# A change to a kernel

A Trainium2 kernel in raw Bass. Each change is traced through the code before it is run; then its result is given, and at the end why.

## The inputs

From the reference program:

~~~python
D_MODEL = 1024
BATCH = 1
SEQ = 512
DEPTH = 2
ROPE_THETA = 500000.0
NORM_EPS = 1e-6
Q_BLOCK = 128
MLA_HEADS = 8
MLA_NOPE_DIM = 64
MLA_ROPE_DIM = 32
MLA_QK_DIM = MLA_NOPE_DIM + MLA_ROPE_DIM
MLA_V_DIM = 64
MLA_Q_RANK = 384
MLA_KV_RANK = 256
CONV_CH = 512
CONV_WIDTH = 31
NSA_HEADS = 8
NSA_KV_GROUPS = 2
NSA_HEAD_DIM = 64
NSA_ROPE_DIM = NSA_HEAD_DIM // 4
NSA_N_BRANCH = 3
CMP_BLOCK = 32
CMP_STRIDE = 16
CMP_HIDDEN = 128
SLC_BLOCK = 64
SLC_TOP_N = 16
WINDOW = 512
NSA_Q_BLOCK = 64
FORCED_BLOCK_SCORE = 1e6
N_MIXERS = 3
D_FF = 4 * D_MODEL
IN_SPLITS = (
    MLA_Q_RANK,
    MLA_KV_RANK,
    MLA_ROPE_DIM,
    2 * CONV_CH,
    NSA_HEADS * NSA_HEAD_DIM,
    2 * NSA_N_BRANCH * NSA_KV_GROUPS * NSA_HEAD_DIM,
    NSA_N_BRANCH * NSA_HEADS,
    N_MIXERS * D_MODEL,
)
D_IN = sum(IN_SPLITS)
SPLIT_IDX = tuple(int(v) for v in np.cumsum(IN_SPLITS)[:-1])
CHUNK = 64
HEAD_DIM = 64
H_SPARSE = 8
H_FOX = 8
H_IDX = 8
D_IDX = 64
TOPK_MAX = 256
D_FF_2 = 2816
def setup_inputs(seed=0):
    out = dict(first_inputs(seed))
    for name, value in second_inputs(seed + 1).items():
        if name != "x":
            out[name + "_2"] = value
    return out
def setup_inputs(seed=0):
    import zlib
    import numpy as np
    out = dict(_drawn_inputs(seed))
    spreads = {}
    factors = {'g_mix': 6.67,
     'g_cq': 8.0,
     'g_ckv': 8.0,
     'g_q_mla': 8.0,
     'g_k_mla': 8.0,
     'b_glu': 8.0,
     'b_dw': 8.0,
     'g_conv_ln': 7.523,
     'b_conv_ln': 8.0,
     'b_conv_out': 8.0,
     'pe_cmp_k': 8.0,
     'pe_cmp_v': 4.383,
     'g_q_nsa': 8.0,
     'g_k_nsa': 8.0,
     'g_ffn': 3.004,
     'mod_b_2': 3.553,
     'norm1_g_2': 5.742,
     'norm2_g_2': 4.446,
     'conv_b_2': 8.0,
     'final_g_2': 2.706}
    for name, (base, spread) in spreads.items():
        noise = np.random.default_rng([zlib.crc32(name.encode()), seed]).standard_normal(out[name].shape)
        drawn = base * np.exp(spread * noise) if base else spread * noise
        out[name] = jnp.asarray(drawn.astype(out[name].dtype))
    for name, factor in factors.items():
        out[name] = (out[name] * factor).astype(out[name].dtype)
    return out
~~~

## The kernel

This version passes the check below. Parts that the changes do not touch are left out, as marked.

~~~python
from contextlib import ExitStack, contextmanager, nullcontext
import numpy as np
import concourse.bass as bass
from concourse import mybir
F32 = mybir.dt.float32
F32R = mybir.dt.float32r
BF16 = mybir.dt.bfloat16
I32 = mybir.dt.int32
ALU = mybir.AluOpType
ACT = mybir.ActivationFunctionType
AX = mybir.AxisListType.X
P = 128
# ... lines 13 to 15 left out
KD = D // P
# ... lines 17 to 30 left out
CHUNK = 8 * P
# ... lines 32 to 116 left out
def slab(m, c):
    return m.ring[:, c % RING, :]
def load_ahead(sp, m, c, done, j):
    sp.wait_ge(done, j)
    sp.dma_start(slab(m, c), m.wstream[chunk_flat(m, c) + RING]).then_inc(m.landed[c % RING], 16)
def load_ahead_loop(sp, m, base, done, iters, body, beside=None):
    with loop(sp, iters) as i:
        for j in range(body):
# ... lines 125 to 127 left out
            sp.dma_start(slab(m, base + j), m.wstream[m.layer * m.per_layer + i * body + (m.stream_base + base + j + RING)])\
                .then_inc(m.landed[(base + j) % RING], 16)
def weights_hi(act, m, base, i, j, body, chunk_done, hi_ready):
    if isinstance(i, int) and i == 0 and j == 0 and m.high_made == chunk_flat(m, base):
        act.sem_inc(hi_ready, 1)
        return
    wait_chunk(act, m, base + j, i, body)
    if j:
        act.wait_ge(chunk_done, i * body + j)
    m.nc.scalar.activation(m.w_hi[:, j % 2, :], slab(m, base + j), ACT.Copy).then_inc(hi_ready, 1)
def high_ahead(act, m, base, count, chunk_done=None):
    wait_chunk(act, m, base + count)
    if chunk_done:
        act.wait_ge(chunk_done, count + count % 2)
    m.nc.scalar.activation(m.w_hi[:, 0, :], slab(m, base + count), ACT.Copy)
    m.high_made = chunk_flat(m, base + count)
def weights_lo(pool, m, base, i, j, body, hi_ready, lo_ready):
    pool.wait_ge(hi_ready, i * body + j + 1)
    m.nc.gpsimd.tensor_tensor(m.w_lo[:, j % 2, :], slab(m, base + j), m.w_hi[:, j % 2, :].bitcast(F32), ALU.subtract)\
        .then_inc(lo_ready, 1)
def weights_lo_loop(pool, m, base, hi_ready, lo_ready, iters, body):
    with loop(pool, iters) as i:
        for j in range(body):
            weights_lo(pool, m, base, i, j, body, hi_ready, lo_ready)
def split_hi(m, k, tile):
    return m.nc.scalar.activation(m.a_hi[:, k, :], tile, ACT.Copy)
def split_lo(m, k, tile):
    return m.nc.vector.tensor_tensor(m.a_lo[:, k, :], tile, m.a_hi[:, k, :].bitcast(F32), ALU.subtract)
def split_source_hi(act, m, source, make, made, src_hi):
    for k in range(KD):
        if make:
            act.wait_ge(made, k + 1)
        if make and make[1]:
            m.nc.scalar.activation(m.a_hi[:, k, :], source(k), ACT.Identity, bias=make[1](k)).then_inc(src_hi, 1)
        else:
            split_hi(m, k, source(k)).then_inc(src_hi, 1)
def split_source_lo(dve, m, source, make, made, src_hi, src_lo):
    if make:
        for k in range(KD):
            make[0](k).then_inc(made, 1)
    for k in range(KD):
        dve.wait_ge(src_hi, k + 1)
        if make and make[1]:
            m.nc.vector.scalar_tensor_tensor(m.a_lo[:, k, :], source(k), make[1](k), m.a_hi[:, k, :].bitcast(F32), ALU.add, ALU.subtract)\
                .then_inc(src_lo, 1)
        else:
            split_lo(m, k, source(k)).then_inc(src_lo, 1)
def unit_tile(w, u):
    return w[:, u * P:(u + 1) * P]
def split_products(pe, m, base, i, j, body, bank, hi_ready, lo_ready, fresh=None):
    w_hi, w_lo = m.w_hi[:, j % 2, :], m.w_lo[:, j % 2, :]
    hi_hi, hi_lo, lo_hi = (w_hi, m.a_hi, hi_ready), (w_hi, m.a_lo, None), (w_lo, m.a_hi, lo_ready)
    order = (hi_hi, lo_hi, hi_lo) if fresh else (hi_hi, hi_lo, lo_hi)
    for p, (w, a, ready) in enumerate(order):
        if ready:
            pe.wait_ge(ready, i * body + j + 1)
        for k in range(KD):
            if fresh and p != 1:
                pe.wait_ge(fresh[p // 2], k + 1)
            mm = m.nc.tensor.matmul(bank, unit_tile(w, k), a[:, k, :], start=(p == 0 and k == 0), stop=(p == 2 and k == KD - 1))
    return mm
def turn_tile(m, dve, tile, buffer, mask, sems, n):
    shuffled, cos_done, sin_done = sems
    nc = m.nc
    nc.vector.stream_shuffle(buffer, tile, mask).then_inc(shuffled, 1)
    nc.vector.tensor_tensor(tile, tile, m.con("cos_n", T), ALU.mult).then_inc(cos_done, 1)
    dve.wait_ge(shuffled, n + 1)
    nc.vector.tensor_tensor(buffer, buffer, m.con("sin_n", T), ALU.mult).then_inc(sin_done, 1)
    dve.wait_ge(cos_done, n + 1)
    dve.wait_ge(sin_done, n + 1)
    nc.vector.tensor_tensor(tile, tile, buffer, ALU.add)
class Beside:
    NAMES = "fill_done fill_hi fill_lo fill_out"
    def __init__(self, m, base, outs, bank, sems):
        self.m, self.base, self.outs, self.count, self.bank = m, base, outs, len(outs), m.ps[:, bank, :]
        self.done, self.hi_ready, self.lo_ready, self.out = sems
    def begin(self, pe):
        pe.sem_inc(self.done, 1)
    def load(self, sp, j):
        if j < self.count:
            load_ahead(sp, self.m, self.base + j, self.lo_ready, 2 * j + 2)
# ... lines 209 to 220 stand in the diff
        if j < self.count:
            m = self.m
            if p == 0:
                pe.wait_ge(self.hi_ready, j + 1)
                if j:
                    pe.wait_ge(self.out, j)
            if p == 2:
                pe.wait_ge(self.lo_ready, 2 * j + 2)
            w, a = ((m.w_hi, m.a_hi), (m.w_hi, m.a_lo), (m.w_lo, m.a_hi))[p]
            for k in range(KD):
                mm = m.nc.tensor.matmul(self.bank, unit_tile(w[:, j % 2, :], k), a[:, k, :], start=(p == 0 and k == 0),
                                        stop=(p == 2 and k == KD - 1))
            if p == 2:
                mm.then_inc(self.done, 1)
    def ahead(self, act):
        high_ahead(act, self.m, self.base, self.count, self.done)
    def copy_out(self, act, j):
        if j < self.count:
            act.wait_ge(self.done, j + 2)
            self.m.nc.scalar.activation(self.outs[j], self.bank, ACT.Copy).then_inc(self.out, 1)
CONV_OPS = CCH * (TAPS + 1)
def conv_taps(m, dve, tapped, first, begin, end):
    nc = m.nc
    w = m.param("w_dw", CCH * TAPS).rearrange("p (c w) -> p c w", c=CCH)
    for n in range(begin, end):
        c, k = divmod(n, TAPS + 1)
        out, source = (m.conv[:, c, :], m.conv_other)[k % 2], m.conv_in[:, c, k:k + T]
        back = 1 if k == TAPS else 2
        if n - back >= first:
            dve.wait_ge(tapped, n - back - first + 1)
        if k == TAPS:
            nc.vector.tensor_tensor(m.conv[:, c, :], m.conv[:, c, :], m.conv_other, ALU.add).then_inc(tapped, 1)
        elif k == 0:
            nc.vector.tensor_scalar(out, source, w[:, c, 0:1], m.param("b_dw", 4)[:, c:c + 1], ALU.mult, ALU.add).then_inc(tapped, 1)
        elif k == 1:
            nc.vector.tensor_scalar(out, source, w[:, c, 1:2], None, ALU.mult).then_inc(tapped, 1)
        else:
            nc.vector.scalar_tensor_tensor(out, source, w[:, c, k:k + 1], out, ALU.mult, ALU.add).then_inc(tapped, 1)
TAPS_RAW, TAPS_MISC, TAPS_CMP, TAPS_MLA, TAPS_ATT = 60, 72, 88, 104, 120
def linear_stage(m, base, iters, body, evac, source=None, make=None, post=None, extra="", dve_side=None,
                 sync_side=None, pool_side=None, squares=False, beside=None, tail=None):
    assert body % RING == 0
    with stage(m, "chunk_done hi_ready lo_ready made src_hi src_lo act_evac dve_evac " + extra) as (block, (
            chunk_done, hi_ready, lo_ready, made, src_hi, src_lo, act_evac, dve_evac, *side)):
        counters = {"act": act_evac, "dve": dve_evac}
        if squares:
            squared, added = side[0:2]
        sq = m.p.rearrange("p (k t) -> p k t", t=T)
        mine = {e: [g for g in range(body) if evac[g][0] == e] for e in ("act", "dve")}
        @block.sync
        def _(sp):
            load_ahead_loop(sp, m, base, lo_ready, iters, body,
                            beside=sync_side and (lambda i, j: sync_side(sp, i, j, *side)))
        @block.gpsimd
        def _(pool):
            if pool_side:
                for j in range(body):
                    weights_lo(pool, m, base, 0, j, body, hi_ready, lo_ready)
                    pool.wait_ge(lo_ready, j + 1)
                    pool_side(pool, j, *side)
            else:
                weights_lo_loop(pool, m, base, hi_ready, lo_ready, iters, body)
        @block.tensor
        def _(pe):
            pe.sem_inc(chunk_done, 1)
            with loop(pe, iters) as i:
                for g in range(body):
                    who = evac[g][0]
                    pe.wait_ge(counters[who], i * len(mine[who]) + mine[who].index(g) + 1)
                    split_products(pe, m, base, i, g, body, m.ps[:, g, :], hi_ready, lo_ready,
                                   (src_hi, src_lo) if source and g == 0 else None).then_inc(chunk_done, 1)
            if tail:
                pe.wait_ge(dve_evac, len(mine["dve"]) + 1)
                tail[0](pe, *side)
        @block.scalar
        def _(act):
            weights_hi(act, m, base, 0, 0, body, chunk_done, hi_ready)
            if source:
                split_source_hi(act, m, source, make, made, src_hi)
            if mine["act"]:
# ... lines 301 to 343 left out
def down_stage(m, base, blocks, update, run=None):
# ... lines 345 to 351 left out
    with stage(m, "chunk_done hi_ready lo_ready src_hi src_lo mod_added updated squared added") as (block, (
            chunk_done, hi_ready, lo_ready, src_hi, src_lo, mod_added, updated, squared, added)):
        @block.sync
        def _(sp):
            def load(i, j, mod):
# ... lines 357 to 360 left out
                sp.dma_start(slab(m, base + j), m.wstream[m.layer * m.per_layer + i * 4 + (m.stream_base + base + j + RING)])\
# ... lines 362 to 369 left out
            for j in range(2 * rest):
                sp.wait_ge(lo_ready, turns * 4 + j + 1)
                sp.dma_start(slab(m, base + j), m.wstream[chunk_flat(m, base + turns * 4 + j) + RING])\
# ... lines 373 to 378 left out
        def products(pe, i, h, first, last):
            for half in range(2):
                j = 2 * h + half
                pe.wait_ge(hi_ready, i * 4 + j + 1)
                passes = ((m.w_hi, m.a_hi, src_hi), (m.w_hi, m.a_lo, src_lo), (m.w_lo, m.a_hi, None))
# ... lines 384 to 543 left out
def stacked_keys(m, pool, high, low, source, half, cut):
# ... lines 545 to 547 left out
    for n in (half, 64 - half):
        in_turn(pool, cut, m.nc.gpsimd.tensor_tensor(m.r(low)[n:n + 64, :], rows, m.r(high)[half:half + 64, :].bitcast(F32), ALU.subtract))
def attention_stage(m, nb, terms, values, biases, weights, out, add=False, gates=(), base=0, taps=None):
    nc = m.nc
    NU = NH * nb
    prob, pt, low, side = m.prob, m.pt_hi, m.pt_lo, m.o_side
    mx, sums, rinv = m.small[:, 0:8], m.small[:, 8:16], m.small[:, 16:24]
    with stage(m, "scores maxed exped inverted scaled transposed hi_out lo_out pv_done side_out half_out o_out tapped "
                  + Beside.NAMES) as (block, (
            scores, maxed, exped, inverted, scaled, transposed, hi_out, lo_out, pv_done, side_out, half_out, o_out, tapped, *side_sems)):
        fill = Beside(m, base, gates, 7, side_sems)
# ... lines 559 to 569 left out
        def _(pe):
# ... lines 571 to 580 left out
                            nc.tensor.matmul(o, q[:, qt * P:(qt + 1) * P], k[:, 0:w], start=(n_ == 0), stop=False)
                        mm = nc.tensor.matmul(o[:, c0:w], m.ident_bf, bias, start=False, stop=True)
                    mm.then_inc(scores, 1)
            def turn(u):
                pe.wait_ge(scaled, u + 1)
                for g, (bank, parts) in enumerate(PT_BANKS):
                    if u:
                        pe.wait_ge(lo_out, 3 * u - 2 + g)
                    for kt, c in parts:
                        for qt in range(kt, TT):
                            at = PROB_AT[qt] + kt * P
                            mm = nc.tensor.transpose(m.ps[:, bank, c + (qt - kt) * P:c + (qt - kt + 1) * P],
                                                     prob[:, u % 2, at:at + P], m.ident)
                    mm.then_inc(transposed, 1)
            def product(u):
                j, b = divmod(u, nb)
                if b == 0 and j:
                    pe.wait_ge(o_out, j)
                for p, (part, ready) in enumerate(((pt, hi_out), (low, lo_out))):
                    pe.wait_ge(ready, 3 * u + 3)
                    for kt in range(TT):
                        mm = nc.tensor.matmul(m.ps[:, 6, kt * P:T], values(j, b, kt),
                                              m.r(part)[:, PT_AT[kt]:PT_AT[kt] + T - kt * P],
                                              start=(b == 0 and p == 0 and kt == 0), stop=(b == nb - 1 and p == 1 and kt == TT - 1))
                mm.then_inc(pv_done, 1)
            fill.begin(pe)
            if early:
                fill.product(pe, 0)
            score(0)
            for u in range(NU):
                if u + 1 < NU:
                    score(u + 1)
                if u:
                    product(u - 1)
                fill.product(pe, u + early)
                turn(u)
            product(NU - 1)
        def heads_out(u):
            for v in ((u - 1,) if u < NU else (NU - 1,)):
                j, b = divmod(v, nb)
                if v >= 0 and b == nb - 1:
                    yield j, v
        @block.vector
        def _(dve):
            def rowmax(u):
                for g, (bank, parts) in enumerate(SCORE_BANKS):
                    dve.wait_ge(scores, 3 * u + g + 1)
                    for qt, c in parts:
                        r = nc.vector.tensor_reduce(mx[:, 4 * (u % 2) + qt:4 * (u % 2) + qt + 1],
                                                    m.ps[:, bank, c:c + P * (qt + 1)], AX, ALU.max, negate=True)
                    r.then_inc(maxed, 1)
            def invert(u):
                j, b = divmod(u, nb)
                s = 4 * (u % 2)
                dve.wait_ge(exped, 3 * u + 3)
                if u >= 2:
                    dve.wait_ge(scaled, u - 1)
                w = weights(j, b)
                nc.vector.reciprocal(rinv[:, s:s + 4], sums[:, s:s + 4]).then_inc(inverted, 1)
                if w is not None:
                    dve.wait_ge(inverted, 2 * u + 1)
                    nc.vector.tensor_tensor(rinv[:, s:s + 4], rinv[:, s:s + 4], w, ALU.mult).then_inc(inverted, 1)
            def lows(u):
                for g, (bank, parts) in enumerate(PT_BANKS):
                    at, w = PT_SPAN[bank]
                    dve.wait_ge(hi_out, 3 * u + g + 1)
                    nc.vector.tensor_tensor(m.r(low)[:, at:at + w], m.ps[:, bank, 0:w], m.r(pt)[:, at:at + w].bitcast(F32), ALU.subtract)\
                        .then_inc(lo_out, 1)
            def finish(u):
                for j, v in heads_out(u):
                    o = out(j // 2)[rows(j), :]
                    product = m.ps[rows(j), 6, :]
                    if add:
                        dve.wait_ge(pv_done, v + 1)
                        nc.vector.tensor_tensor(o, o, product, ALU.add).then_inc(half_out, 1)
                        dve.wait_ge(half_out, j + 1)
                        dve.wait_ge(side_out, j + 1)
                        nc.vector.tensor_tensor(o, o, side[rows(j), :], ALU.add).then_inc(o_out, 1)
                    else:
                        dve.wait_ge(side_out, j + 1)
# ... lines 661 to 666 stand in the diff
                    if taps:
                        conv_taps(m, dve, tapped, taps, taps + 2 * u, taps + 2 * u + 1)
                    invert(u + 1)
                finish(u)
# ... lines 671 to 676 stand in the diff
            def exps(u):
                if u >= 2:
                    act.wait_ge(transposed, 3 * (u - 1))
                for g, (bank, parts) in enumerate(SCORE_BANKS):
                    act.wait_ge(maxed, 3 * u + g + 1)
                    for qt, c in parts:
                        s = 4 * (u % 2) + qt
                        a = nc.scalar.activation(prob[:, u % 2, PROB_AT[qt]:PROB_AT[qt] + P * (qt + 1)], m.ps[:, bank, c:c + P * (qt + 1)],
                                                 ACT.Exp, bias=mx[:, s:s + 1], accum_out=sums[:, s:s + 1])
                    a.then_inc(exped, 1)
            def finish(u):
                for j, v in heads_out(u):
                    act.wait_ge(pv_done, v + 1)
                    nc.scalar.activation(side[rows(j), :], m.ps[other(j), 6, :], ACT.Copy).then_inc(side_out, 1)
            fill.high(act, 0)
            exps(0)
            for u in range(NU):
                if u + 1 < NU:
                    exps(u + 1)
                if u == 0:
                    fill.high(act, 1)
                finish(u)
                for g, (bank, parts) in enumerate(PT_BANKS):
                    at, w = PT_SPAN[bank]
                    act.wait_ge(transposed, 3 * u + g + 1)
                    if u:
                        act.wait_ge(pv_done, u)
                    nc.scalar.activation(m.r(pt)[:, at:at + w], m.ps[:, bank, 0:w], ACT.Copy).then_inc(hi_out, 1)
                if u % 3 == 2 - early:
                    fill.copy_out(act, u // 3)
                    fill.high(act, u // 3 + 2)
            finish(NU)
            fill.ahead(act)
        @block.gpsimd
        def _(pool):
            for u in range(NU):
                j, b = divmod(u, nb)
                s = 4 * (u % 2)
                pool.wait_ge(inverted, (u + 1) * (1 if weights(j, b) is None else 2))
                for qt in range(TT):
# ... lines 717 to 724 stand in the diff
    with stage(m, "chunk_done hi_ready lo_ready src_hi src_lo gated added unparked mod_added mod_summed") as (block, (
            chunk_done, hi_ready, lo_ready, src_hi, src_lo, gated, added, unparked, mod_added, mod_summed)):
        later = REST_MERGE if modulate else ()
        @block.sync
        def _(sp):
            for j in range(4 * NB):
                for n in later[j:j + 1]:
                    load_modulation(m, sp, n, REST_MERGE[0], mod_added)
                load_ahead(sp, m, base + j, lo_ready, j + 1)
                if parked and j == 9:
                    sp.wait_ge(src_lo, 4 * NB)
                    sp.dma_start(m.x, m.parked).then_inc(unparked, 16)
            if parked:
                sp.wait_ge(unparked, 16)
        @block.gpsimd
        def _(pool):
            weights_lo_loop(pool, m, base, hi_ready, lo_ready, NB, 4)
        @block.tensor
        def _(pe):
            pe.sem_inc(chunk_done, 1)
            for b in range(NB):
                for j in range(4):
                    if b:
                        pe.wait_ge(gated, 8 * (b - 1) + 2 * j + 2)
                    pe.wait_ge(hi_ready, 4 * b + j + 1)
                    passes = ((m.w_hi, m.a_hi, src_hi), (m.w_hi, m.a_lo, src_lo), (m.w_lo, m.a_hi, None))
                    for p, (w, a, ready) in enumerate(passes):
                        if p == 2:
                            pe.wait_ge(lo_ready, 4 * b + j + 1)
                        for k in range(4):
                            if j == 0 and ready:
                                pe.wait_ge(ready, 4 * b + k + 1)
                            for n in range(2):
                                mm = nc.tensor.matmul(m.ps[:, 2 * j + n, :], unit_tile(w[:, j % 2, :], 4 * n + k),
                                                      a[:, 4 * (b % 2) + k, :], start=(p == 0 and k == 0),
                                                      stop=(p == 2 and k == 3))
                    mm.then_inc(chunk_done, 1)
            if modulate:
                pe.wait_ge(gated, 8 * (NB - 1) + 2)
                over_partitions(m, [m.mod_accs[:, q, :] for q in (0, 3)], 0).then_inc(mod_summed, 1)
        @block.scalar
        def _(act):
            def cut(b):
                if b:
                    act.wait_ge(chunk_done, 4 * b - 3)
                for k in range(4):
                    split_hi(m, 4 * (b % 2) + k, branches[b][0](k)).then_inc(src_hi, 1)
            cut(0)
            weights_hi(act, m, base, 0, 0, 4, chunk_done, hi_ready)
            for b in range(NB):
                for j in range(1, 4):
                    weights_hi(act, m, base, b, j, 4, chunk_done, hi_ready)
                if b + 1 < NB:
                    cut(b + 1)
                    weights_hi(act, m, base, b, 4, 4, chunk_done, hi_ready)
            high_ahead(act, m, base, 4 * NB, chunk_done)
        @block.vector
        def _(dve):
            adds = 0
            def cut(b):
                for k in range(4):
                    dve.wait_ge(src_hi, 4 * b + k + 1)
                    split_lo(m, 4 * (b % 2) + k, branches[b][0](k)).then_inc(src_lo, 1)
            def gate(b, j):
                nonlocal adds
                _, gates, bias = branches[b]
                dve.wait_ge(chunk_done, 4 * b + j + 2)
                for n in (2 * j, 2 * j + 1):
                    mix, part = m.p[:, n * T:(n + 1) * T], m.pt[:, (n % 2) * T:(n % 2 + 1) * T]
                    if b and adds >= 2:
                        dve.wait_ge(added, adds - 1 + n % 2)
                    if bias:
                        r = nc.vector.scalar_tensor_tensor(part, m.ps[:, n, :], bias(n), gates(n), ALU.add, ALU.mult)
                    else:
                        r = nc.vector.tensor_tensor(part if b else mix, m.ps[:, n, :], gates(n), ALU.mult)
                    r.then_inc(gated, 1)
                if b:
                    for n in (2 * j, 2 * j + 1):
                        mix, part = m.p[:, n * T:(n + 1) * T], m.pt[:, (n % 2) * T:(n % 2 + 1) * T]
                        dve.wait_ge(gated, 8 * b + n + 1)
                        if b > 1:
                            dve.wait_ge(added, 8 * (b - 2) + n + 1)
                        nc.vector.tensor_tensor(mix, mix, part, ALU.add).then_inc(added, 1)
# ... lines 808 to 817 left out
            if modulate:
                dve.wait_ge(mod_summed, 1)
                for n, part in enumerate((2, 5)):
                    add_modulation_bias(m, part, 1, m.ps[:, 0, KD * n:KD * (n + 1)])
# ... lines 822 to 824 left out
def mla_project_stage(m):
    nc = m.nc
    base = C1["mla"]
# ... lines 828 to 832 left out
    with stage(m, "chunk_done unit_done squared taken q_out rope_out k_out v_hi v_out shuffled cos_done sin_done turned "
# ... lines 834 to 842 left out
        def _(pe):
# ... lines 844 to 856 left out
            for u, (kind, n) in enumerate(units):
# ... lines 858 to 860 left out
                if kind == "value":
                    if n == 0:
                        wait_chunk(pe, m, base + c)
                    for k in range(2):
                        mm = nc.tensor.matmul(bank(u), m.raw[:, 3 + k, n * P:(n + 1) * P], slab(m, base + c)[:, k * T:(k + 1) * T],
                                              start=(k == 0), stop=(k == 1))
                else:
# ... lines 868 to 870 left out
                    for k in range(count):
                        mm = nc.tensor.matmul(bank(u), unit_tile(slab(m, base + c), (n % 2) * count + k), m.raw[:, first + k, :],
# ... lines 873 to 934 left out
def head_norm_stage(m, gates):
# ... lines 936 to 948 left out
    with stage(m, "picked sums_out filled varied rooted step inverted sized turned cut_hi cut_lo spread normed "
                  + Beside.NAMES) as (block, (
            picked, sums_out, filled, varied, rooted, step, inverted, sized, turned, cut_hi, cut_lo, spread, normed, *side)):
        fill = Beside(m, C1["gate"], gates, 5, side)
# ... lines 953 to 957 left out
        def _(pool):
            for n in range(2 * len(gates)):
                fill.low(pool, n)
# ... lines 961 to 1031 left out
    base, count, BANKS = C1["raw"], 20, 6
# ... lines 1033 to 1120 left out
def split_terms(m, slot):
    w_hi, w_lo = m.w_hi[:, slot, :], m.w_lo[:, slot, :]
    return ((w_hi, m.a_hi), (w_hi, m.a_lo), (w_lo, m.a_hi))
# ... lines 1124 to 1132 left out
    base = C1["misc"]
# ... lines 1134 to 1197 left out
def compress_stage(m, latents):
    nc = m.nc
    base = C1["cmp"]
# ... lines 1201 to 1207 left out
    tiles = [tile for part in latents for tile in part[0]]
    with stage(m, "chunk_done keys_shifted values_shifted sig silu squared added summed rooted step inverted diag_done "
# ... lines 1210 to 1228 left out
        def _(dve):
# ... lines 1230 to 1249 left out
            for n, (part, gain, _) in enumerate(latents):
                dve.wait_ge(spread_done, n + 1)
                for k, tile in enumerate(part):
# ... lines 1253 to 1257 left out
        def _(pe):
            for which in range(2):
                pe.wait_ge((keys_shifted, values_shifted)[which], 4)
                pe.wait_ge(placed, which + 1)
                for p in range(16):
                    if p % 8 == 0:
                        wait_chunk(pe, m, base + 2 * which + p // 8)
                    w = slab(m, base + 2 * which + p // 8)[:, (p % 8) * P:(p % 8 + 1) * P]
# ... lines 1266 to 1284 left out
            for which in range(2):
                pe.wait_ge(silu, which + 1)
                wait_chunk(pe, m, base + 4 + which)
                if which == 0:
                    nc.tensor.matmul(m.ps[0:64, 2, 0:62], slab(m, base + 4)[:, 0:64], m.hid[:, 0, :], start=True, stop=True)\
                        .then_inc(chunk_done, 1)
                else:
                    for g in range(2):
                        mm = nc.tensor.matmul(m.ps[0:NCMP, 3 + g, 0:64], m.hid[:, 1, g * NCMP:(g + 1) * NCMP],
                                              slab(m, base + 5)[:, 0:64], start=True, stop=True)
# ... lines 1295 to 1313 left out
def compressed_attention_stage(m, gates, base):
    nc = m.nc
    W = TT * NCMP
    with stage(m, "dup scores masked maxed centred exped summed inverted weighted scaled transposed copied pv_done o_out "
# ... lines 1318 to 1320 left out
        fill = Beside(m, base, gates, 7, side)
# ... lines 1322 to 1332 left out
        def _(pool):
            count = [cut, 0]
            low = 0
            for b in range(2):
                for g in range(2):
                    stacked_keys(m, pool, m.k_hi[:, 2 * b + g, :], m.k_lo[:, 2 * b + g, :], m.raw[:, 9 + b, :], 64 * g, count)
                    fill.low(pool, low)
                    low += 1
                    pool.wait_ge(fill.lo_ready, low)
            for j in range(NH):
                stacked_query(m, pool, m.q_cut[:, j, :], m.raw[:, 5 + j // 2, :], 64 * (j % 2), count)
                fill.low(pool, low)
                low += 1
                pool.wait_ge(fill.lo_ready, min(low, 2 * len(gates)))
# ... lines 1347 to 1430 left out
def gate_stage(m, base, rest, logits, modulate=False, conv=False):
# ... lines 1432 to 1613 left out
def add_modulation_bias(m, first, count, sums):
    part = slice(KD * first, KD * (first + count))
    return m.nc.vector.tensor_tensor(m.mod[:, part], sums, m.param("mod_b", 48)[:, part], ALU.add)
# ... lines 1617 to 1629 left out
def rest_modulation(m, dve, n, first, mod_added):
    k, part = rest_chunk(n)
    acc, weights, c = m.mod_accs[:, part, :], m.rest_slots[:, n % REST_SLOTS, :], m.con("cvec", KD)[:, k:k + 1]
# ... lines 1633 to 1640 left out
    base = C2["misc"]
# ... lines 1642 to 1683 left out
def index_stage(m):
# ... lines 1685 to 1687 left out
    neg, absx, low, ex = (m.small[:, 192 + 16 * 0:224], m.small[:, 224:256], m.small[:, 0:32], m.small[:, 32:64])
# ... lines 1689 to 1691 left out
    with stage(m, "step log_exp logf_done summed cum_done filled rows_set started scored rectified") as (block, (
# ... lines 1693 to 1729 left out
        def _(dve):
# ... lines 1731 to 1733 left out
            nc.vector.tensor_scalar(low, neg, 0.0, None, ALU.max).then_inc(step, 1)
            dve.wait_ge(log_exp, 2)
            dve.wait_ge(step, 3)
            nc.vector.tensor_tensor(low, low, ex, ALU.add).then_inc(step, 1)
            dve.wait_ge(step, 4)
            nc.vector.tensor_scalar(m.logf, low, -1.0, None, ALU.mult).then_inc(logf_done, 1)
# ... lines 1740 to 1784 left out
    base = C2["fox"] + 8
# ... lines 1786 to 1821 left out
    base = C2["ff_up"]
# ... lines 1823 to 1910 left out
def second_layer(m, par):
# ... lines 1912 to 1916 left out
    mod = lambda part: lambda k: m.mod[:, 8 * part + k:8 * part + k + 1]
    gain = lambda a: lambda k: m.gains[:, 8 * a + k:8 * a + k + 1]
    def gated_add(part):
        return lambda e, bank, n, _=None: nc.vector.scalar_tensor_tensor(m.x[:, n, :], bank, column(m.mod, n + 8 * part), m.x[:, n, :],
# ... lines 1921 to 1988 left out
def build(nc, wstream, modw_first, modw, par1, par2, con, causal, tri, vecs, pos, xT, outT, upto=None):
    with ExitStack() as ctx:
# ... lines 1991 to 1994 left out
        w_hi, w_lo = (ctx.enter_context(nc.sbuf_tensor(n_, [P, 2, CHUNK], F32R)) for n_ in ("weights_hi", "weights_lo"))
# ... lines 1996 to 2012 left out
        m.parked = nc.dram_tensor("layer_input", [P, KD, T], F32, kind="Internal").ap()
# ... lines 2014 to 2028 left out
        m.w_hi, m.w_lo, m.a_hi, m.a_lo = w_hi[:, :, :], w_lo[:, :, :], a_hi[:, :, :], a_lo[:, :, :]
# ... lines 2030 to 2228 left out
def rest_chunks(w):
    parts = w.reshape(KD, P, 6, D)
    return np.stack([parts[k, :, 2 + part] for k, part in map(rest_chunk, range(REST))])
# ... lines 2232 to 2294 left out
~~~

## The check

Each version is built for the chip and then run in the instruction-level simulator with its race detector on. The run must end, and the outputs must be finite and agree with the reference within bounds. A version can fail by a data race, a semaphore race, a deadlock, NaN or inf, wrong values, a read of memory that it has not written, or a refusal by the build. The simulator fills memory that was never written with NaN and refuses most reads of bytes that still belong to an earlier tile.

## Change 1, to the kernel above

~~~diff
--- before.py
+++ after.py
@@ -209,12 +209,12 @@
     def high(self, act, j):
         if j < self.count:
             weights_hi(act, self.m, self.base, 0, j, self.count, self.done, self.hi_ready)
-    def low(self, pool, n):
+    def low(self, engine, n, tensor_tensor=None):
         j, half = divmod(n, 2)
         if j < self.count:
             part = slice(half * (CHUNK // 2), (half + 1) * (CHUNK // 2))
-            pool.wait_ge(self.hi_ready, j + 1)
-            self.m.nc.gpsimd.tensor_tensor(self.m.w_lo[:, j % 2, part], slab(self.m, self.base + j)[:, part],
+            engine.wait_ge(self.hi_ready, j + 1)
+            (tensor_tensor or self.m.nc.gpsimd.tensor_tensor)(self.m.w_lo[:, j % 2, part], slab(self.m, self.base + j)[:, part],
                                            self.m.w_hi[:, j % 2, part].bitcast(F32), ALU.subtract).then_inc(self.lo_ready, 1)
     def product(self, pe, n):
         j, p = divmod(n, 3)
@@ -661,6 +661,7 @@
                         nc.vector.tensor_tensor(o, product, side[rows(j), :], ALU.add).then_inc(o_out, 1)
             rowmax(0)
             invert(0)
+            fill.low(dve, 0, nc.vector.tensor_tensor)
             for u in range(NU):
                 if u + 1 < NU:
                     rowmax(u + 1)
@@ -671,6 +672,8 @@
                 lows(u)
                 if taps:
                     conv_taps(m, dve, tapped, taps, taps + 2 * u + (u + 1 < NU), taps + 2 * u + 2)
+                if (u + 1) % 3 < 2:
+                    fill.low(dve, (u + 1) // 3 * 2 + (u + 1) % 3, nc.vector.tensor_tensor)
             finish(NU)
         @block.scalar
         def _(act):
@@ -717,8 +720,6 @@
                     v = prob[:, u % 2, PROB_AT[qt]:PROB_AT[qt] + P * (qt + 1)]
                     r = nc.gpsimd.tensor_scalar(v, v, rinv[:, s + qt:s + qt + 1], None, ALU.mult)
                 r.then_inc(scaled, 1)
-                if u % 3 < 2:
-                    fill.low(pool, u // 3 * 2 + u % 3)
 def merge_stage(m, base, branches, parked=False, modulate=False):
     nc = m.nc
     NB = len(branches)
~~~

### Trace

1. Hunks in order.
   - `Beside.low` takes any engine and an optional `tensor_tensor`. It reads `slab` and `m.w_hi`, writes half of `m.w_lo[:, j % 2]`, waits on `hi_ready` and increments `lo_ready`.
   - The vector block of `attention_stage` calls `fill.low(dve, 0, ...)` after `invert(0)`.
   - After `lows(u)` and the taps, it calls low number `(u+1)//3*2 + (u+1)%3` when `(u+1)%3 < 2`.
   - The Pool calls `if u % 3 < 2: fill.low(pool, ...)` go.

2. Are all halves still made, once each? Pool used 0, 1, 2, 3, 4, 5 at u=0, 1, 3, 4, 6, 7. The vector engine makes 0 before the loop, 1 after u=0, 2 after u=2, 3 after u=3, 4 after u=5 and 5 after u=6. At u=1 and u=4, (u+1)%3 is 2 and nothing is issued. The last trip is new: u+1=NU. With NU=8, 8%3=2, so none. With NU=16 it gives number 11, j=5. `if j < self.count` stops that unless there are six gates; `product(u + early)` reaches only n=15 or 16, which does not finish a sixth gate. The sequence is the same.

3. Other callers: `fill.low(pool, n)` and `fill.low(pool, low)` pass the engine positionally, so `tensor_tensor or self.m.nc.gpsimd.tensor_tensor` keeps Pool there. `fill` and `nc` are in scope in the vector block. Empty `gates` give count 0, and neither a wait nor an instruction is issued.

4. Operand legality: w_lo is F32R and w_hi is bitcast to F32. The vector engine already subtracts such a bitcast in `split_lo`. Both inputs cover all 128 partitions from the same start quadrant, so the Trainium skill's hang condition for inputs in different quadrants is not met. All operands lie in SBUF. The shared port with Pool costs only time.

5. Could w_lo be overwritten while TensorE still reads it? Low 4 (j=2, slot 0) waits `hi_ready >= 3`. That third increment comes from `weights_hi` with j=2, which first does `act.wait_ge(chunk_done, 2)`. `begin` gives 1, and product 0's p=2 matmul gives 2 on completion. So slot 0's reads are over before ScalarE writes w_hi and before the subtraction. In general hi_ready j+1 implies done ≥ j, which is product j-2 complete.

6. Is w_hi or the slab reused too early? Product j at p=2 waits `lo_ready >= 2j+2`, so done for j implies both halves have read w_hi. `load` waits for that same count before refilling the slab. The count now comes from the vector queue alone, strict FIFO, with no Pool increment left in this stage, so no second source can satisfy the wait. `fill.ahead` waits done ≥ count + count%2, which covers the last slot-0 product and hence its lows.

7. Can the longer vector queue close a cycle? First trip: low 0 needs hi_ready 1, given by `fill.high(act, 0)` before `exps(0)`. Low 1 also needs only 1. It follows `lows(0)`, which needs hi_out 3, which needs turn(0) at PE u=0. TensorE first needs lo_ready 2 at n=2, in u=2, or u=1 if early is 1. Both come after turn(0), so this closes.

8. Middle trips: low 2 after u=2 needs hi_ready 2, from `high(1)` at ScalarE u=0, needing only done 1. Low 3 follows u=3; TensorE n=5 stands at u=5 or 4, after turn(3). Low 4 after u=5 needs hi_ready 3 from ScalarE u=2 or 1, where done 2 comes from n=2, already fed. Low 5 follows u=6; n=8 stands at u=8 or 7, after turn(6). In general low 2j+1 depends on turn(3j), before its consumer at 3j+2-early.

9. Could the load ring stall this? Chunk j is requested once low 2(j-RING)+1 is done. With at least two slots, high(2) needs low 1 (vector u=0) and is issued at ScalarE u=2 or 1, while high(3) needs low 3 (vector u=3) at ScalarE u=5 or 4. RING's value is among the lines left out; a single slot would make high(1) wait for low 1 behind hi_out(0). The landed-semaphore ring suggests several slots, though that line is not printed.

10. The neighbours are `lows` and `conv_taps`, which touch pt, low and conv buffers, not w_lo. Pool loses only its `fill.low` calls; `scaled` still follows `inverted`. Ending `finish(NU)` reads nothing that the extra lows write.

11. No fault was found. The riskiest access is the vector write of w_lo slot j%2 against earlier matmuls, closed by `engine.wait_ge(self.hi_ready, j + 1)` behind `act.wait_ge(chunk_done, i * body + j)`. A deadlock through the unseen ring length is the remaining doubt; the forecast is a pass.

Verdict before the run: it passes the check (chance of passing: 90 in 100).

### Result

The version passed the check. It also gave the right result on a Trainium2 chip.

## Why change 1 passed

A near version deadlocked:

~~~text
DeadlockException: Deadlock detected!
simulate(): machine quiescent with 41 timeline(s) still parked — deadlock:
  core 0 I-17939: parked on SemWait { wait: SyncWait { sync_type: semaphore, id: 206, ant_name: Some("fill_lo_1"), wait_mode: sem_ge_imm, wait_value: Some(2), wait_reg: None }, receive_overhead_ns: 0 }
  core 0 I-18016: parked on SemWait { wait: SyncWait { sync_type: semaphore, id: 206, ant_name: Some("fill_lo_1"), wait_mode: sem_ge_imm, wait_value: Some(2), wait_reg: None }, receive_overhead_ns: 29 }
[cut]
~~~

From that version to this one:

~~~diff
--- before.py
+++ after.py
@@ -662,4 +662,5 @@
             rowmax(0)
             invert(0)
+            fill.low(dve, 0, nc.vector.tensor_tensor)
             for u in range(NU):
                 if u + 1 < NU:
@@ -672,6 +673,6 @@
                 if taps:
                     conv_taps(m, dve, tapped, taps, taps + 2 * u + (u + 1 < NU), taps + 2 * u + 2)
-                if u % 3 < 2:
-                    fill.low(dve, u // 3 * 2 + u % 3, nc.vector.tensor_tensor)
+                if (u + 1) % 3 < 2:
+                    fill.low(dve, (u + 1) // 3 * 2 + (u + 1) % 3, nc.vector.tensor_tensor)
             finish(NU)
         @block.scalar
~~~

The change could most easily have broken at the order between the vector queue and the tensor queue. At trip u the tensor engine runs `fill.product(pe, u + early)` before `turn(u)`. Inside its loop the vector engine reaches a low only after `lows(u)`, which waits on `hi_out`, hence on `transposed` from `turn(u)`.

In the near version low 1 stood after `lows(1)`. With `early` equal to 1, product n=2 comes at u=1 and waits `pe.wait_ge(self.lo_ready, 2 * j + 2)`, that is 2. `turn(1)` is behind that wait, and low 1 is behind `turn(1)`: a cycle. The message shows two instructions parked on `fill_lo_1` for value 2. They are likely this product and `load_ahead` for j=0, whose wait has the same value; the message does not name their engines.

In the passing version `fill.low(dve, 0, nc.vector.tensor_tensor)` precedes the loop, and `if (u + 1) % 3 < 2:` puts low 2j+1 after `lows(3j)`. Its consumer stands at u=3j+2-early, so at the earliest one trip later. The rule comes from the code: a wait must not precede, on its queue, work that its own increment needs.

The trace in hindsight. The forecast was right. Step 7 decided it: low 1 hangs only on `turn(0)`, while its consumer comes at u=2, or u=1 if `early` is 1. Step 8 carries this to every j, and its trip numbers recount correctly. Step 9 rested on the left-out value of RING; the run settles that the actual ring does not stall this schedule. A ring of one slot is not run. Step 11 named the w_lo reuse as the riskiest access, and step 5 closes it; the near version's run shows that the narrower margin was the one trip that step 8 found.

To carry over. When work moves to another engine's in-order queue, check for each trip that the moved increment does not stand behind something that its waiter's queue issues only after the wait. Do this for each value of an offset such as `early`.
